# Two layers of gated FFNs around differential attention and a gMLP

A Trainium2 kernel in Tile, and a series of changes to it. Each change is traced through the code, then its result is given.

The kernel keeps the activations transposed in eight resident `x` tiles and runs, for each of two layers, a gated FFN, a mixer (differential attention in the first layer, a gMLP in the second) and a second gated FFN. Large products are three F32R matmuls over high and low halves, those of the weights made by `split`; TensorE accumulates in PSUM banks of the tags `pp`, `ps` and `po`, and ScalarE and VectorE evacuate them. Inside the mixers, `interleave` runs generator tasks against a small time model and so fixes the order in which instructions are emitted, with `after` lists naming what must come first. Tile derives the semaphores and gives each tile a slot of its tag, so `bufs` and the position of the last read decide when a slot can be written again.

## The inputs

The reference program's inputs, by name, type and shape:

~~~text
x: float32 [1, 512, 1024]
ffn1_norm: float32 [2, 1024]
ffn1_w_gate_up: float32 [2, 1024, 5632]
ffn1_w_down: float32 [2, 2816, 1024]
mix_norm: float32 [2, 1024]
ffn2_norm: float32 [2, 1024]
ffn2_w_gate_up: float32 [2, 1024, 5632]
ffn2_w_down: float32 [2, 2816, 1024]
attn_w_in: float32 [1, 1024, 3072]
attn_w_out: float32 [1, 1024, 1024]
attn_q_norm: float32 [1, 64]
attn_k_norm: float32 [1, 64]
attn_lambda_q1: float32 [1, 64]
attn_lambda_k1: float32 [1, 64]
attn_lambda_q2: float32 [1, 64]
attn_lambda_k2: float32 [1, 64]
attn_subln: float32 [1, 128]
gmlp_w_in: float32 [1, 1024, 4096]
gmlp_b_in: float32 [1, 4096]
gmlp_ln_g: float32 [1, 2048]
gmlp_ln_b: float32 [1, 2048]
gmlp_w_s: float32 [1, 8, 128, 128]
gmlp_b_s: float32 [1, 8, 128]
gmlp_w_out: float32 [1, 2048, 1024]
gmlp_b_out: float32 [1, 1024]
~~~

## The kernel

This version passes the check below.

~~~python
import math
from contextlib import ExitStack
import concourse.bass as bass
import concourse.tile as tile
from concourse import mybir
from concourse.masks import make_identity
from concourse._compat import with_exitstack
F32 = mybir.dt.float32
F32R = mybir.dt.float32r
BF16 = mybir.dt.bfloat16
I32 = mybir.dt.int32
AF = mybir.ActivationFunctionType
ALU = mybir.AluOpType
AX = mybir.AxisListType
P = 128
S = 512
NT = S // P
D = 1024
KT = D // P
FF = 2816
FT = FF // P
FH = FT // 2
H = 8
HD = 64
G = 8
RMS_EPS = 1e-6
LN_EPS = 1e-5
LAM_INIT = 0.8 - 0.6 * math.exp(-0.3 * 0)
MASK = -1e30
RSQRT_MAGIC = float(0x5F3759DF)
C_GAIN = 0
C_BOUT = 48
C_SUBLN = 56
C_QN = 57
C_KN = 58
C_BU = 59
C_LAM = 75
N_SMALL = C_LAM + 4 * HD
DOWN_CUT = 6
O_BUFS = 4
U_BUFS = 4
QK_BUFS = 5
BANKS = {"pp": 4, "ps": 3, "po": 1}
HOP = 0.2
END = "end"
@with_exitstack
def kernel_body(
    ctx: ExitStack,
    tc: tile.TileContext,
    xT: bass.AP,
    small: bass.AP,
    gate_up: bass.AP,
    down: bass.AP,
    w_qk: bass.AP,
    w_v: bass.AP,
    w_ao: bass.AP,
    w_gv: bass.AP,
    w_gu: bass.AP,
    w_go: bass.AP,
    w_s: bass.AP,
    b_s: bass.AP,
    b_in: bass.AP,
    ln_g: bass.AP,
    ln_b: bass.AP,
    out: bass.AP,
):
    nc = tc.nc
    const = ctx.enter_context(tc.tile_pool(name="const", bufs=1))
    acts = ctx.enter_context(tc.tile_pool(name="acts", bufs=1))
    wraw = ctx.enter_context(tc.tile_pool(name="wraw", bufs=2))
    wsplit = ctx.enter_context(tc.tile_pool(name="wsplit", bufs=5))
    stat = ctx.enter_context(tc.tile_pool(name="stat", bufs=2))
    psum = ctx.enter_context(tc.tile_pool(name="psum", bufs=8, space=bass.MemoryType.PSUM))
    def bank(name, tag="ps"):
        return psum.tile([P, 512], F32, tag=tag, name=name, bufs=BANKS[tag])
    sm = const.tile([P, N_SMALL], F32, name="sm")
    x = [acts.tile([P, S], F32, name=f"x{k}") for k in range(KT)]
    xh = [acts.tile([P, S], F32R, name=f"xh{k}") for k in range(KT)]
    xl = [acts.tile([P, S], F32R, name=f"xl{k}") for k in range(KT)]
    ident = const.tile([P, P], F32, name="ident")
    make_identity(nc, ident)
    ident_b = const.tile([P, P], BF16, name="ident_b")
    make_identity(nc, ident_b)
    mask_b = const.tile([P, P], BF16, name="mask_b")
    nc.gpsimd.memset(mask_b, 0.0)
    nc.gpsimd.affine_select(
        out=mask_b, in_=mask_b, compare_op=ALU.is_ge, fill=MASK, base=0,
        pattern=[[-1, P]], channel_multiplier=1,
    )
    ones = const.tile([P, P], F32, name="ones")
    nc.vector.memset(ones, 1.0)
    ones_r = const.tile([P, P], F32R, name="ones_r")
    nc.scalar.activation(ones_r, ones, AF.Copy)
    def f32(ap):
        return ap.bitcast(F32)
    def load(src, n, name):
        raw = wraw.tile([P, 2048], F32, tag="raw", name=name)
        nc.sync.dma_start(raw[:, :n], src)
        return raw
    def split(raw, lo, n, name):
        wh = wsplit.tile([P, 1024], F32R, tag="wh", name=name + "h")
        wl = wsplit.tile([P, 1024], F32R, tag="wl", name=name + "l")
        nc.scalar.activation(wh[:, :n], raw[:, lo:lo + n], AF.Copy)
        nc.vector.tensor_tensor(wl[:, :n], raw[:, lo:lo + n], f32(wh[:, :n]), op=ALU.subtract)
        return wh, wl
    def mm3(ps, sh, sl, mh, ml, start, stop):
        nc.tensor.matmul(ps, sh, mh, start=start, stop=False)
        nc.tensor.matmul(ps, sh, ml, start=False, stop=False)
        nc.tensor.matmul(ps, sl, mh, start=False, stop=stop)
    def rsqrt(v, n, name):
        y = stat.tile([P, n], F32, tag=f"rs_y{n}", name=name + "y")
        t = stat.tile([P, n], F32, tag=f"rs_t{n}", name=name + "t")
        nc.vector.tensor_scalar(
            y.bitcast(I32), v.bitcast(I32), -0.5, RSQRT_MAGIC, op0=ALU.mult, op1=ALU.add
        )
        for _ in range(3):
            nc.vector.tensor_tensor(t, y, y, op=ALU.mult)
            nc.vector.scalar_tensor_tensor(t, t, -0.5, v, op0=ALU.mult, op1=ALU.mult)
            nc.vector.scalar_tensor_tensor(y, t, 1.5, y, op0=ALU.add, op1=ALU.mult)
        return y
    class Norm:
        def __init__(self, layer, kind, name):
            self.g0 = C_GAIN + (layer * 3 + kind) * KT
            self.name = name
            self.acc = stat.tile([P, S], F32, tag="sqacc", name=name + "acc", bufs=1)
        def add(self, k):
            self.halves(k)
            self.square(k)
        def halves(self, k):
            g = sm[:, self.g0 + k:self.g0 + k + 1]
            nc.scalar.activation(xh[k], x[k], AF.Copy, scale=g)
            nc.vector.scalar_tensor_tensor(xl[k], x[k], g, f32(xh[k]), op0=ALU.mult, op1=ALU.subtract)
        def square(self, k):
            if k == 0:
                nc.scalar.activation(self.acc, x[k], AF.Square)
            else:
                sq = stat.tile([P, S], F32, tag="sq", name=f"{self.name}sq{k}")
                nc.scalar.activation(sq, x[k], AF.Square)
                nc.vector.tensor_tensor(self.acc, self.acc, sq, op=ALU.add)
        def rstd(self):
            ps = bank(self.name + "ss", "po")
            for n in range(NT):
                nc.tensor.matmul(
                    ps[:, n:n + 1], self.acc[:, n * P:(n + 1) * P], ones[:, 0:1], start=True, stop=True
                )
            v = stat.tile([P, NT], F32, tag="rs_v4", name=self.name + "v")
            nc.vector.tensor_scalar(v, ps[:, :NT], 1.0 / D, RMS_EPS, op0=ALU.mult, op1=ALU.add)
            return rsqrt(v, NT, self.name)
        def rows(self, r):
            rh = stat.tile([P, NT], F32R, tag="rh", name=self.name + "rh")
            rl = stat.tile([P, NT], F32, tag="rl", name=self.name + "rl")
            nc.vector.tensor_scalar(rh, r, 1.0, None, op0=ALU.mult)
            nc.vector.tensor_tensor(rl, r, f32(rh), op=ALU.subtract)
            ps = bank(self.name + "rb", "po")
            for part, half in ((f32(rh), "h"), (rl, "l")):
                dg = stat.tile([P, NT, P], F32R, tag="sq", name=f"{self.name}dg{half}")
                nc.vector.tensor_tensor(
                    dg,
                    ident.unsqueeze(1).broadcast_to([P, NT, P]),
                    part.unsqueeze(2).broadcast_to([P, NT, P]),
                    op=ALU.mult,
                )
                nc.tensor.matmul(
                    ps, ones_r, dg.rearrange("p a b -> p (a b)"), start=(half == "h"), stop=(half == "l")
                )
            rb = stat.tile([P, S], F32, tag="rb", name=self.name + "rbs", bufs=1)
            nc.scalar.activation(rb, ps, AF.Copy)
            return rb
    def begin(norm):
        raw = wraw.tile([P, 2048], F32, tag="raw", name="w0")
        cuts = [(0, 1), (1, 2), (2, 4), (4, 6), (6, 8)]
        for a, b in cuts:
            for k in range(a, b):
                nc.sync.dma_start(x[k], xT[k])
            nc.sync.dma_start(raw[:, a * 256:b * 256], gate_up[0, 0][:, a * 256:b * 256])
        nc.sync.dma_start(sm[:, C_BOUT:], small[:, C_BOUT:])
        parts = [
            [wsplit.tile([P, 1024], F32R, tag=t, name=f"w0{q}{t}") for t in ("wh", "wl")] for q in range(2)
        ]
        for a, b in cuts:
            wh, wl = parts[a // 4]
            src, dst = raw[:, a * 256:b * 256], slice(a % 4 * 256, (a % 4 + b - a) * 256)
            norm.halves(a)
            nc.scalar.activation(wh[:, dst], src, AF.Copy)
            nc.vector.tensor_tensor(wl[:, dst], src, f32(wh[:, dst]), op=ALU.subtract)
            for k in range(a + 1, b):
                norm.halves(k)
        for k in range(KT):
            norm.square(k)
        return parts
    def ffn(layer, which, norm, nxt):
        f = layer * 2 + which
        nm = f"f{f}"
        with ExitStack() as c:
            hp = c.enter_context(tc.tile_pool(name=nm + "h", bufs=1, reuse_waits="tile"))
            tp = c.enter_context(tc.tile_pool(name=nm + "t", bufs=2, reuse_waits="tile"))
            def gated(j, jj, ps):
                gt = tp.tile([P, S], F32, tag="gt", name=f"{nm}g{j}")
                nc.vector.tensor_tensor(gt, ps[0], rb, op=ALU.mult)
                nc.scalar.activation(gt, gt, AF.Silu)
                ut = tp.tile([P, S], F32, tag="ut", name=f"{nm}u{j}")
                nc.vector.tensor_tensor(ut, ps[1], rb, op=ALU.mult)
                nc.vector.tensor_tensor(ut, ut, gt, op=ALU.mult)
                a = hp.tile([P, S], F32R, tag=f"hh{jj}", name=f"{nm}hh{j}")
                b = hp.tile([P, S], F32R, tag=f"hl{jj}", name=f"{nm}hl{j}")
                nc.scalar.activation(a, ut, AF.Copy)
                nc.vector.tensor_tensor(b, ut, f32(a), op=ALU.subtract)
                hh.append(a)
                hl.append(b)
            first = which == 0 and layer == 0
            rb = None
            for half in range(2):
                hh, hl, late = [], [], []
                for jj in range(FH):
                    j = half * FH + jj
                    if first and j == 0:
                        parts = begin(norm)
                    else:
                        raw = load(gate_up[f, j], 2 * D, f"{nm}gu{j}")
                        parts = [split(raw, q * D, D, f"{nm}w{j}{q}") for q in range(2)]
                    ps = [bank(f"{nm}p{j}{u}", "ps" if first and j == 1 else "pp") for u in range(2)]
                    for k in range(KT):
                        wh, wl = parts[k // 4]
                        for u in range(2):
                            c0 = slice((k % 4 * 2 + u) * P, (k % 4 * 2 + u + 1) * P)
                            mm3(ps[u], wh[:, c0], wl[:, c0], xh[k], xl[k], k == 0, k == KT - 1)
                        if rb is None and jj == first:
                            if k == 3:
                                r = norm.rstd()
                            elif k == KT - 1:
                                rb = norm.rows(r)
                    late.append((j, jj, ps))
                    if rb is not None:
                        for unit in late:
                            gated(*unit)
                        late = []
                for m in range(KT):
                    raw = load(down[f, half, m], FH * P, f"{nm}d{half}{m}")
                    parts = [
                        split(raw, 0, DOWN_CUT * P, f"{nm}dw{half}{m}a"),
                        split(raw, DOWN_CUT * P, (FH - DOWN_CUT) * P, f"{nm}dw{half}{m}b"),
                    ]
                    pt = bank(f"{nm}dp{half}{m}", "pp")
                    for k in range(FH):
                        wh, wl = parts[k // DOWN_CUT]
                        c0 = slice((k % DOWN_CUT) * P, (k % DOWN_CUT + 1) * P)
                        mm3(pt, wh[:, c0], wl[:, c0], hh[k], hl[k], k == 0, k == FH - 1)
                    nc.vector.scalar_tensor_tensor(x[m], pt, 0.5, x[m], op0=ALU.mult, op1=ALU.add)
                    if half == 1:
                        if nxt is not None:
                            nxt.add(m)
                        else:
                            nc.sync.dma_start(out[m], x[m])
    class Weights:
        def __init__(self, srcs):
            self.srcs, self.raws, self.parts, self.ready = srcs, {}, {}, {}
        def fetch(self, i):
            if i < len(self.srcs) and i not in self.raws:
                self.raws[i] = load(self.srcs[i][1], 2048, f"{self.srcs[i][0]}r")
        def use(self, p):
            for q in range(p, p + 3):
                if q < 2 * len(self.srcs) and q not in self.parts:
                    self.fetch(q // 2)
                    self.parts[q] = split(self.raws[q // 2], q % 2 * 1024, 1024, f"{self.srcs[q // 2][0]}s{q % 2}")
                    self.ready[q] = yield 0, [("A", 0.95), ("D", 1.14)], False
            self.fetch((p + 2) // 2 + 1)
            yield 0, [], self.ready[p]
    def interleave(tasks):
        done, state, sent, now = {}, {}, {}, 0.0
        clock = {"A": 0.0, "D": 0.0}
        todo = list(tasks)
        while todo:
            best, first = None, None
            for task in todo:
                name, after, gen = task
                if any(d.lstrip("<") not in done for d in after):
                    continue
                at = max([state.get(name, 0.0)] + [done[d] for d in after if d[0] != "<"])
                if at <= now:
                    best = task
                    break
                if first is None or at < first:
                    first = at
            if best is None:
                now = first
                continue
            name, after, gen = best
            try:
                products, chain, wait = gen.send(sent.get(name))
            except StopIteration:
                done[name] = max(now, state.get(name, 0.0))
                todo.remove(best)
                continue
            now += products
            t = now
            for e, d in chain:
                t = max(t + HOP, clock[e]) + d
                clock[e] = t
            sent[name] = t
            if wait == END:
                done[name] = t + HOP
                todo.remove(best)
            else:
                state[name] = t + HOP if wait is True else max(now, wait or 0.0)
    def project(weights, p, nm, norm, rr, taken):
        ps = [bank(f"{nm}p{n}", "pp") for n in range(NT)]
        def products(k, n):
            wh, wl = weights.parts[p + k // 2]
            c0, t0 = slice(k % 2 * 512, (k % 2 + 1) * 512), slice(n * P, (n + 1) * P)
            mm3(ps[n], xh[k][:, t0], xl[k][:, t0], wh[:, c0], wl[:, c0], k == 0, k == KT - 1)
        for k in range(KT - 2):
            if k % 2 == 0:
                yield from weights.use(p + k // 2)
            for n in range(NT):
                products(k, n)
                if n % 2 == 1:
                    yield 1.3, [], False
        if not rr:
            rr["r"] = norm.rstd()
        yield from weights.use(p + 3)
        for n in range(NT):
            products(KT - 2, n)
            products(KT - 1, n)
            yield 1.3, taken(n, ps[n]), False
    def attention(norm, nxt):
        with ExitStack() as c:
            a2 = c.enter_context(tc.tile_pool(name="a2", bufs=2, reuse_waits="tile"))
            kg = const.tile([P, 1], F32, name="kg")
            nc.vector.tensor_scalar(
                kg, sm[:, C_KN:C_KN + 1], sm[:, C_QN:C_QN + 1], HD ** -0.5, op0=ALU.mult, op1=ALU.mult
            )
            sg = const.tile([P, 1], F32, name="sg")
            nc.vector.tensor_scalar(sg, sm[:, C_SUBLN:C_SUBLN + 1], 1.0 - LAM_INIT, None, op0=ALU.mult)
            lq = sm[:, C_LAM:C_LAM + 4 * HD].rearrange("p (a b d) -> p a b d", a=2, b=2)
            lp = const.tile([P, 2, HD], F32, name="lp")
            nc.vector.tensor_tensor(lp, lq[:, :, 0, :], lq[:, :, 1, :], op=ALU.mult)
            ls = const.tile([P, 2], F32, name="ls")
            nc.vector.reduce_sum(ls, lp, axis=AX.X)
            nc.scalar.activation(ls, ls, AF.Exp)
            nlam = const.tile([P, 1], F32, name="nlam")
            nc.vector.tensor_tensor(nlam, ls[:, 1:2], ls[:, 0:1], op=ALU.subtract)
            nc.vector.tensor_scalar(nlam, nlam, -LAM_INIT, None, op0=ALU.add)
            order = [("qk", 0), ("v", 0), ("qk", 1), ("qk", 2), ("qk", 3), ("v", 1)] + [("w", hp) for hp in range(4)]
            srcs, where = [], {}
            for w, i in order:
                where[w, i] = 2 * len(srcs)
                if w == "w":
                    srcs.append((f"aw{i}", w_ao[i]))
                else:
                    srcs += [(f"a{w}{i}{t}", (w_qk if w == "qk" else w_v)[i, t]) for t in range(2)]
            weights = Weights(srcs)
            rr = {}
            qks, ssqs, kts, rqs, vts, ocs, sms, es, ats, ons, outs = {}, {}, {}, {}, {}, {}, {}, {}, {}, {}, {}
            def qk_block(hp):
                nm = f"qk{hp}"
                ssqs[hp] = stat.tile([P, NT, 8], F32, tag="ssq", name=nm + "ssq")
                def taken(n, ps):
                    sq = stat.tile([P, S], F32, tag="sq", name=f"{nm}sq{n}")
                    nc.scalar.activation(sq, ps, AF.Square)
                    qks[hp, n] = a2.tile([P, 512], F32, tag="qk", name=f"{nm}n{n}", bufs=QK_BUFS)
                    nc.scalar.activation(qks[hp, n], ps, AF.Copy)
                    nc.vector.reduce_sum(ssqs[hp][:, n, :], sq.rearrange("p (g d) -> p g d", d=HD), axis=AX.X)
                    return [("A", 1.0), ("D", 0.6)]
                yield from project(weights, where["qk", hp], nm, norm, rr, taken)
            def v_block(b):
                vts[b] = a2.tile([P, NT, 512], F32, tag="vt", name=f"vt{b}", bufs=2)
                def taken(n, ps):
                    nc.scalar.activation(vts[b][:, n, :], ps, AF.Copy, scale=rr["r"][:, n:n + 1])
                    return [("A", 0.6)]
                yield from project(weights, where["v", b], f"v{b}", norm, rr, taken)
            def qk_norm(hp):
                nm = f"qk{hp}"
                if "r2" not in rr:
                    r2 = rr["r2"] = const.tile([P, NT], F32, name="r2")
                    nc.vector.tensor_tensor(r2, rr["r"], rr["r"], op=ALU.mult)
                    nc.vector.tensor_scalar(r2, r2, 1.0 / HD, None, op0=ALU.mult)
                rs = stat.tile([P, NT, 8], F32, tag="rsv", name=nm + "rsv")
                nc.vector.tensor_tensor(
                    rs, ssqs[hp], rr["r2"].unsqueeze(2).broadcast_to([P, NT, 8]), op=ALU.mult
                )
                rsf = rs.rearrange("p a b -> p (a b)")
                nc.vector.tensor_scalar(rsf, rsf, RMS_EPS, None, op0=ALU.add)
                y = rsqrt(rsf, NT * 8, nm)
                rq = rqs[hp] = a2.tile([P, NT, 8], F32, tag="rq", name=nm + "rq", bufs=3)
                nc.vector.tensor_tensor(
                    rq, y.rearrange("p (a b) -> p a b", b=8),
                    rr["r"].unsqueeze(2).broadcast_to([P, NT, 8]), op=ALU.mult,
                )
                yield 0, [("D", 2.8)], True
                for n in range(NT):
                    kk = qks[hp, n][:, 256:512].rearrange("p (g d) -> p g d", d=HD)
                    nc.vector.tensor_tensor(
                        kk, kk, rq[:, n, 4:8].unsqueeze(2).broadcast_to([P, 4, HD]), op=ALU.mult
                    )
                yield 0, [("D", 1.3)], END
            def qk_turn(hp):
                nm = f"qk{hp}"
                kts[hp] = {}
                for j in (0, 2, 1, 3):
                    pt = bank(f"{nm}t{j}")
                    for n in range(NT):
                        nc.tensor.transpose(pt[:, n * P:(n + 1) * P], qks[hp, n][:, j * P:(j + 1) * P], ident)
                    th = a2.tile([P, S], F32R, tag="qk"[j // 2] + "Th", name=f"{nm}Th{j}", bufs=3)
                    tl = a2.tile([P, S], F32R, tag="qk"[j // 2] + "Tl", name=f"{nm}Tl{j}", bufs=3)
                    if j < 2:
                        nc.scalar.activation(th, pt, AF.Copy)
                        nc.vector.tensor_tensor(tl, pt, f32(th), op=ALU.subtract)
                    else:
                        nc.scalar.activation(th, pt, AF.Copy, scale=kg)
                        nc.vector.scalar_tensor_tensor(tl, pt, kg, f32(th), op0=ALU.mult, op1=ALU.subtract)
                    kts[hp][j] = (th, tl)
                    yield 0.44, [("A", 0.57), ("D", 0.69)], END if j == 3 else False
            def scores(h, i):
                hp, hh, nm = h // 2, h % 2, f"a{h}"
                qT, kT, rq = kts[hp][hh], kts[hp][2 + hh], rqs[hp]
                if i == 0:
                    sms[h] = stat.tile([P, 2, NT], F32, tag="sums", name=nm + "sums", bufs=4)
                sums = sms[h]
                L = (i + 1) * P
                ee = []
                pss = [bank(f"{nm}s{i}{cc}") for cc in range(2)]
                rows = [slice(cc * HD, (cc + 1) * HD) for cc in range(2)]
                for a, b in ((0, 0), (0, 1), (1, 0)):
                    for cc in range(2):
                        c0 = rows[cc]
                        nc.tensor.matmul(
                            pss[cc][:, :L], qT[a][c0, i * P:L], kT[b][c0, :L], start=(a + b == 0), stop=False
                        )
                for cc in range(2):
                    nc.tensor.matmul(pss[cc][:, i * P:L], ident_b, mask_b, start=False, stop=True)
                for cc in range(2):
                    ps = pss[cc]
                    mx = stat.tile([P, 2], F32, tag="mx", name=f"{nm}m{i}{cc}", bufs=8)
                    nc.vector.reduce_max(mx[:, 0:1], ps[:, :L], axis=AX.X)
                    sc = rq[:, i, hh * 2 + cc:hh * 2 + cc + 1]
                    nc.vector.tensor_scalar(mx[:, 1:2], mx[:, 0:1], sc, -1.0, op0=ALU.mult, op1=ALU.mult)
                    if cc == 0:
                        e = a2.tile([P, L], F32, tag=f"e{i}", name=f"{nm}e{i}{cc}", bufs=2)
                    else:
                        e = a2.tile([P, S], F32, tag="e", name=f"{nm}e{i}{cc}", bufs=2)[:, :L]
                    nc.scalar.activation(
                        e, ps[:, :L], AF.Exp, bias=mx[:, 1:2], scale=sc, accum_out=sums[:, cc, i:i + 1]
                    )
                    ee.append(e)
                cf = stat.tile([P, 1], F32, tag="cf", name=f"{nm}cf{i}", bufs=8)
                nc.vector.reciprocal(cf, sums[:, 1, i:i + 1])
                nc.vector.tensor_scalar(cf, cf, sums[:, 0, i:i + 1], nlam, op0=ALU.mult, op1=ALU.mult)
                nc.vector.scalar_tensor_tensor(ee[0], ee[1], cf, ee[0], op0=ALU.mult, op1=ALU.add)
                es[h, i] = ee[0]
                yield (
                    0.17 * (i + 1) + 0.16,
                    [("D", 0.7 + 0.27 * i), ("A", 0.86 + 0.22 * i), ("D", 0.4), ("D", 0.25 + 0.13 * i)], END,
                )
            def turn(h, i):
                nm, L = f"a{h}", (i + 1) * P
                e = es.pop((h, i))
                pt = bank(f"{nm}at{i}")
                for j in range(i + 1):
                    nc.tensor.transpose(pt[:, j * P:(j + 1) * P], e[:, j * P:(j + 1) * P], ident)
                at = a2.tile([P, L], F32, tag=f"at{i}", name=f"{nm}atT{i}", bufs=1)
                nc.scalar.activation(at, pt[:, :L], AF.Copy)
                ats[h, i] = at
                yield 0.11 * (i + 1), [("A", 0.25 + 0.09 * i)], END
            def values(h, i):
                at = ats.pop((h, i))
                if i == 0:
                    ocs[h] = bank(f"a{h}o", "po")
                for j in range(i + 1):
                    nc.tensor.matmul(
                        ocs[h][:, i * P:(i + 1) * P], at[:, j * P:(j + 1) * P],
                        vts[h // 4][:, j, h % 4 * P:(h % 4 + 1) * P],
                        start=(j == 0), stop=(j == i),
                    )
                yield 0.22 * (i + 1), [], END
            def head_norm(h):
                nm, sums = f"a{h}", sms.pop(h)
                oc = a2.tile([P, S], F32, tag="on", name=nm + "on", bufs=2)
                nc.scalar.activation(oc, ocs.pop(h), AF.Copy)
                sq = stat.tile([P, S], F32, tag="sq", name=nm + "sq")
                nc.scalar.activation(sq, oc, AF.Square)
                ss = stat.tile([P, NT], F32, tag="oss", name=nm + "ss")
                nc.vector.reduce_sum(ss, sq.rearrange("p (n e) -> p n e", e=P), axis=AX.X)
                yield 0, [("A", 1.0), ("D", 0.6)], True
                r0 = stat.tile([P, NT], F32, tag="or0", name=nm + "r0")
                nc.vector.reciprocal(r0, sums[:, 0, :])
                v = stat.tile([P, NT], F32, tag="ov", name=nm + "v")
                nc.vector.tensor_tensor(v, ss, r0, op=ALU.mult)
                nc.vector.tensor_tensor(v, v, r0, op=ALU.mult)
                nc.vector.tensor_scalar(v, v, 1.0 / P, RMS_EPS, op0=ALU.mult, op1=ALU.add)
                y = rsqrt(v, NT, nm)
                nc.vector.tensor_tensor(y, y, r0, op=ALU.mult)
                on = oc.rearrange("p (n e) -> p n e", e=P)
                nc.vector.tensor_tensor(on, on, y.unsqueeze(2).broadcast_to([P, NT, P]), op=ALU.mult)
                ons[h] = on
                yield 0, [("D", 3.4)], END
            def head_turn(h):
                nm, on = f"a{h}", ons.pop(h)
                pt = bank(nm + "ot")
                for n in range(NT):
                    nc.tensor.transpose(pt[:, n * P:(n + 1) * P], on[:, n, :], ident)
                oh = a2.tile([P, S], F32R, tag="oh", name=nm + "oh", bufs=O_BUFS)
                ol = a2.tile([P, S], F32R, tag="ol", name=nm + "ol", bufs=O_BUFS)
                nc.scalar.activation(oh, pt, AF.Copy, scale=sg)
                nc.vector.scalar_tensor_tensor(ol, pt, sg, f32(oh), op0=ALU.mult, op1=ALU.subtract)
                outs[h] = (oh, ol)
                yield 0.44, [("A", 0.57), ("D", 0.66)], END
            def out_part(hp):
                last = order[-1] == ("w", hp)
                for m in range(KT):
                    p = where["w", hp] + m // 4
                    if m % 4 == 0:
                        yield from weights.use(p)
                    wh, wl = weights.parts[p]
                    pt = bank(f"aop{hp}{m}", "pp")
                    for k in range(2):
                        c0 = slice((m % 4 * 2 + k) * P, (m % 4 * 2 + k + 1) * P)
                        oh, ol = outs[hp * 2 + k]
                        mm3(pt, wh[:, c0], wl[:, c0], oh, ol, k == 0, k == 1)
                    nc.vector.tensor_tensor(x[m], pt, x[m], op=ALU.add)
                    if last:
                        nxt.add(m)
                        yield 1.3, [("D", 0.6), ("A", 1.1), ("D", 1.3)], False
                    else:
                        yield 1.3, [("D", 0.6)], False
            tasks = []
            for hp in range(4):
                after = [f"z{hp}"] + ([f"<s{h}.3" for h in (2 * hp - 4, 2 * hp - 3)] if hp >= 2 else [])
                tasks.append((f"t{hp}", after, qk_turn(hp)))
                tasks.append((f"z{hp}", [f"qk{hp}"], qk_norm(hp)))
                for h in (2 * hp, 2 * hp + 1):
                    for i in range(NT):
                        q = h * NT + i
                        at = lambda d: [f"{(q - d) // NT}.{(q - d) % NT}"] if q >= d else []
                        tasks.append((f"p{h}.{i}", [f"e{h}.{i}", f"v{h // 4}"] + [f"<p{t}" for t in at(1)]
                                      + ([f"<n{h - 1}"] if h >= 1 else []), values(h, i)))
                        tasks.append((f"e{h}.{i}", [f"s{h}.{i}"] + [f"<p{t}" for t in at(NT)]
                                      + [f"<e{t}" for t in at(1)], turn(h, i)))
                        tasks.append((f"s{h}.{i}", [f"t{hp}"] + [f"<e{t}" for t in at(2 * NT)]
                                      + [f"<s{t}" for t in at(1)], scores(h, i)))
                    tasks.append((f"n{h}", [f"p{h}.3"], head_norm(h)))
                    tasks.append((f"o{h}", [f"n{h}"] + ([f"w{(h - O_BUFS) // 2}"] if h >= O_BUFS else []),
                                  head_turn(h)))
            prev = []
            for w, i in order:
                if w == "w":
                    tasks.append((f"w{i}", [f"o{2 * i}", f"o{2 * i + 1}"] + prev, out_part(i)))
                else:
                    tasks.append((f"{w}{i}", prev, qk_block(i) if w == "qk" else v_block(i)))
                prev = [f"{w}{i}"]
            interleave(tasks)
    def gmlp(norm, nxt):
        with ExitStack() as c:
            ap = c.enter_context(tc.tile_pool(name="gp", bufs=1, reuse_waits="tile"))
            a2 = c.enter_context(tc.tile_pool(name="g2", bufs=2, reuse_waits="tile"))
            wT = ap.tile([P, G, P], F32, name="wT")
            nc.sync.dma_start(wT, w_s)
            nc.gpsimd.affine_select(
                out=wT, in_=wT, compare_op=ALU.is_ge, fill=0.0, base=0,
                pattern=[[0, G], [1, P]], channel_multiplier=-1,
            )
            bs = ap.tile([P, G, P], F32, name="bs")
            nc.sync.dma_start(bs, b_s.unsqueeze(0).broadcast_to([P, G, P]))
            v32 = [ap.tile([P, 2 * D], F32, name=f"gv{n}") for n in range(NT)]
            st = ap.tile([P, NT, 4, 6], F32, name="lnst")
            mv = ap.tile([P, NT, 2], F32, name="lnmv")
            order = [("v", b) for b in range(4)] + [("u", c) for c in range(8)]
            order += [("w", 0)] + [("u", c) for c in range(8, 12)] + [("w", 1)]
            order += [("u", c) for c in range(12, 16)] + [("w", 2), ("w", 3)]
            srcs, where, pieces = [], {}, 0
            for w, b in order:
                where[w, b] = pieces
                if w == "u":
                    pieces += 1
                    if b % 2 == 0:
                        srcs.append((f"gu{b}", w_gu[b // 2]))
                else:
                    pieces += 4
                    srcs += [(f"g{w}{b}{t}", (w_gv if w == "v" else w_go)[b, t]) for t in range(2)]
            weights = Weights(srcs)
            rr, us, gts = {}, {}, {}
            def row(src, b, tag):
                t = a2.tile([P, 512], F32, tag=tag, name=f"{tag}{b}", bufs=1)
                nc.sync.dma_start(t, src[:, b * 512:(b + 1) * 512].broadcast_to([P, 512]))
                return t
            def v_block(b):
                br = row(b_in, 4 + b, "bin")
                def taken(n, ps):
                    z = v32[n][:, b * 512:(b + 1) * 512]
                    nc.vector.scalar_tensor_tensor(z, ps, rr["r"][:, n:n + 1], br, op0=ALU.mult, op1=ALU.add)
                    nc.scalar.activation(z, z, AF.Gelu)
                    nc.vector.bn_stats(st[:, n, b, :], z)
                    return [("D", 0.66), ("A", 0.5), ("D", 0.6)]
                yield from project(weights, where["v", b], f"gv{b}", norm, rr, taken)
            def u_tile(c):
                if "rb" not in rr:
                    rr["rb"] = norm.rows(rr["r"])
                yield from weights.use(where["u", c])
                wh, wl = weights.parts[where["u", c]]
                ps = bank(f"gup{c}", "pp")
                for k in range(KT):
                    c0 = slice(k * P, (k + 1) * P)
                    mm3(ps, wh[:, c0], wl[:, c0], xh[k], xl[k], k == 0, k == KT - 1)
                    if k % 2 == 1 and k < KT - 1:
                        yield 1.3, [], False
                ut = us[c] = a2.tile([P, S], F32, tag="gut", name=f"gut{c}", bufs=U_BUFS)
                nc.vector.tensor_tensor(ut, ps, rr["rb"], op=ALU.mult)
                nc.scalar.activation(ut, ut, AF.Gelu, bias=sm[:, C_BU + c:C_BU + c + 1])
                yield 1.3, [("D", 0.6), ("A", 0.6)], END
            def layer_norm():
                for n in range(NT):
                    nc.vector.bn_aggr(mv[:, n, :], st[:, n].rearrange("p a b -> p (a b)"))
                v = stat.tile([P, NT], F32, tag="rs_v4", name="lnv")
                nc.vector.tensor_scalar(v, mv[:, :, 1], LN_EPS, None, op0=ALU.add)
                rr["y"] = rsqrt(v, NT, "ln")
                yield 0, [("D", 4.0)], END
            def affine(b):
                gr, lr = row(ln_g, b, "lng"), row(ln_b, b, "lnb")
                for n in range(NT):
                    vv = v32[n][:, b * 512:(b + 1) * 512]
                    nc.vector.scalar_tensor_tensor(vv, vv, mv[:, n, 0:1], gr, op0=ALU.subtract, op1=ALU.mult)
                    nc.vector.scalar_tensor_tensor(vv, vv, rr["y"][:, n:n + 1], lr, op0=ALU.mult, op1=ALU.add)
                    yield 0, [("D", 1.3)], END if n == NT - 1 else True
            def mix(c):
                b, j, g = c // 4, c % 4, c // 2
                if j == 0:
                    gts[b] = (
                        a2.tile([P, 4, S], F32R, tag="gh", name=f"gh{b}"),
                        a2.tile([P, 4, S], F32R, tag="gl", name=f"gl{b}"),
                    )
                gh, gl = (t[:, j, :] for t in gts[b])
                ps = bank(f"gs{c}")
                for n in range(NT):
                    nc.tensor.matmul(
                        ps[:, n * P:(n + 1) * P], v32[n][:, c * P:(c + 1) * P], wT[:, g, :], start=True, stop=True
                    )
                ut = us.pop(c)
                t = a2.tile([P, S], F32, tag="gst", name=f"gst{c}", bufs=1)
                nc.vector.tensor_tensor(
                    t.rearrange("p (n t) -> p n t", t=P), ps.rearrange("p (n t) -> p n t", t=P),
                    bs[:, g, :].unsqueeze(1).broadcast_to([P, NT, P]), op=ALU.add,
                )
                nc.vector.tensor_tensor(ut, ut, t, op=ALU.mult)
                nc.scalar.activation(gh, ut, AF.Copy)
                nc.vector.tensor_tensor(gl, ut, f32(gh), op=ALU.subtract)
                yield 0.87, [("D", 1.2), ("A", 0.5), ("D", 0.6)], END
            def out_part(b):
                gh, gl = gts[b]
                for m in range(KT):
                    p = where["w", b] + m // 2
                    if m % 2 == 0:
                        yield from weights.use(p)
                    wh, wl = weights.parts[p]
                    pt = bank(f"gop{b}{m}", "pp")
                    for k in range(4):
                        c0 = slice((m % 2 * 4 + k) * P, (m % 2 * 4 + k + 1) * P)
                        mm3(pt, wh[:, c0], wl[:, c0], gh[:, k, :], gl[:, k, :], k == 0, k == 3)
                    if b == 0:
                        nc.vector.scalar_tensor_tensor(
                            x[m], pt, sm[:, C_BOUT + m:C_BOUT + m + 1], x[m], op0=ALU.add, op1=ALU.add
                        )
                    else:
                        nc.vector.tensor_tensor(x[m], pt, x[m], op=ALU.add)
                    if b == 3:
                        nxt.add(m)
                        yield 2.6, [("D", 0.6), ("A", 1.1), ("D", 1.3)], False
                    else:
                        yield 2.6, [("D", 0.6)], False
            tasks = []
            for c in range(16):
                b = c // 4
                tasks.append((f"m{c}", [f"u{c}", f"f{b}"] + ([f"w{b - 2}"] if b >= 2 else []), mix(c)))
                if c % 4 == 3:
                    tasks.append((f"f{b}", ["ln"] + ([f"<m{4 * b - 1}"] if b else []), affine(b)))
            tasks.append(("ln", ["v3"], layer_norm()))
            prev = []
            for w, b in order:
                after = [f"m{c}" for c in range(4 * b, 4 * b + 4)] if w == "w" else []
                if w == "u" and b >= U_BUFS:
                    after = [f"<m{b - U_BUFS}"]
                tasks.append((f"{w}{b}", prev + after, {"v": v_block, "u": u_tile, "w": out_part}[w](b)))
                prev = [f"<{w}{b}"]
            interleave(tasks)
    nc.sync.dma_start(sm[:, :C_BOUT], small[:, :C_BOUT])
    n0 = Norm(0, 0, "n0")
    n1 = Norm(0, 1, "n1")
    ffn(0, 0, n0, n1)
    n2 = Norm(0, 2, "n2")
    attention(n1, n2)
    n3 = Norm(1, 0, "n3")
    ffn(0, 1, n2, n3)
    n4 = Norm(1, 1, "n4")
    ffn(1, 0, n3, n4)
    n5 = Norm(1, 2, "n5")
    gmlp(n4, n5)
    ffn(1, 1, n5, None)
def _layout(i):
    import numpy as np
    f = {k: np.asarray(v) for k, v in i.items()}
    a = {}
    a["xT"] = f["x"][0].T.reshape(KT, P, S)
    gains = np.stack([f["ffn1_norm"], f["mix_norm"], f["ffn2_norm"]], 1)
    cols = [gains.reshape(6 * KT, P).T, f["gmlp_b_out"][0].reshape(KT, P).T, f["attn_subln"][0][:, None]]
    for n in ("attn_q_norm", "attn_k_norm"):
        cols.append(np.concatenate([f[n][0], f[n][0]])[:, None])
    cols.append(f["gmlp_b_in"][0, :2 * D].reshape(16, P).T)
    lam = np.concatenate([f["attn_lambda_" + n][0] for n in ("q1", "k1", "q2", "k2")])
    cols.append(np.broadcast_to(lam, (P, 4 * HD)))
    a["small"] = np.concatenate(cols, 1)
    gu = np.stack([f["ffn1_w_gate_up"], f["ffn2_w_gate_up"]], 1).reshape(4, KT, P, 2, FT, P)
    a["gate_up"] = gu.transpose(0, 4, 2, 1, 3, 5).reshape(4, FT, P, 2 * D)
    dn = np.stack([f["ffn1_w_down"], f["ffn2_w_down"]], 1).reshape(4, 2, FH, P, KT, P)
    a["down"] = dn.transpose(0, 1, 4, 3, 2, 5).reshape(4, 2, KT, P, FH * P)
    def moving(w):
        k, n = w.shape
        w = w.reshape(2, 4, P, n // 512, 512)
        return w.transpose(3, 0, 2, 1, 4).reshape(n // 512, 2, P, 2048)
    w = f["attn_w_in"][0]
    qk = np.stack([w[:, :D].reshape(D, 4, 256), w[:, D:2 * D].reshape(D, 4, 256)], 2)
    a["w_qk"] = moving(qk.reshape(D, 2 * D))
    a["w_v"] = moving(w[:, 2 * D:])
    wo = f["attn_w_out"][0].reshape(4, 2, P, KT, P)
    a["w_ao"] = wo.transpose(0, 2, 3, 1, 4).reshape(4, P, 2048)
    w = f["gmlp_w_in"][0]
    a["w_gv"] = moving(w[:, 2 * D:])
    a["w_gu"] = w[:, :2 * D].reshape(KT, P, 4, 2, 2, P).transpose(2, 3, 1, 4, 0, 5).reshape(8, P, 2048)
    wg = f["gmlp_w_out"][0].reshape(4, 4, P, 2, 4, P)
    a["w_go"] = wg.transpose(0, 3, 2, 4, 1, 5).reshape(4, 2, P, 2048)
    a["w_s"] = f["gmlp_w_s"][0].transpose(2, 0, 1)
    a["b_s"] = f["gmlp_b_s"][0]
    a["b_in"] = f["gmlp_b_in"]
    a["ln_g"] = f["gmlp_ln_g"]
    a["ln_b"] = f["gmlp_ln_b"]
    return {k: np.ascontiguousarray(v) for k, v in a.items()}
_INS = [
    "xT", "small", "gate_up", "down", "w_qk", "w_v", "w_ao", "w_gv", "w_gu", "w_go", "w_s", "b_s",
    "b_in", "ln_g", "ln_b",
]
def kernel(**inputs):
    import numpy as np
    import concourse.bacc as _bacc
    import concourse.tile as _tile
    from concourse import mybir as _mybir
    from concourse.bass_utils import run_bass_kernel_spmd as _run
    laid = _layout(inputs)
    nc = _bacc.Bacc("TRN2", target_bir_lowering=False, num_devices=1)
    arrays, args = {}, []
    for name in _INS:
        a = laid[name]
        arrays[f"in_{name}_dram"] = a
        args.append(nc.dram_tensor(f"in_{name}_dram", a.shape, _mybir.dt.from_np(a.dtype), kind="ExternalInput").ap())
    args.append(nc.dram_tensor("out_dram", (KT, P, S), F32, kind="ExternalOutput").ap())
    with _tile.TileContext(nc) as tc:
        kernel_body(tc, *args)
    r = _run(nc, [arrays], core_ids=[0])
    got = r.results[0]["out_dram"]
    return np.ascontiguousarray(got.reshape(D, S).T)[None]
~~~

## The check

Each version is built for the chip and then run in the instruction-level simulator with its race detector on. The run must end, and the outputs must be finite and agree with the reference within bounds. A version can fail by a data race (a PSUM bank conflict among them), a semaphore race, a deadlock, NaN or inf, wrong values, a read of memory that it has not written, or a refusal by the build. The simulator fills memory that was never written with NaN and refuses most reads of bytes that still belong to an earlier tile. Tile gives a tile its slot at its first write; tiles of one tag take their slots in the order in which the code first writes them, while other ready work may be reordered; a deadlock over slots is found when the kernel is built.

## Change 1, to the kernel above

~~~diff
--- before.py
+++ after.py
@@ -400,8 +400,8 @@
                     pt = bank(f"{nm}t{j}")
                     for n in range(NT):
                         nc.tensor.transpose(pt[:, n * P:(n + 1) * P], qks[hp, n][:, j * P:(j + 1) * P], ident)
-                    th = a2.tile([P, S], F32R, tag="qk"[j // 2] + "Th", name=f"{nm}Th{j}", bufs=3)
-                    tl = a2.tile([P, S], F32R, tag="qk"[j // 2] + "Tl", name=f"{nm}Tl{j}", bufs=3)
+                    th = a2.tile([P, S], F32R, tag=f"qkTh{j}", name=f"{nm}Th{j}", bufs=2)
+                    tl = a2.tile([P, S], F32R, tag=f"qkTl{j}", name=f"{nm}Tl{j}", bufs=2)
                     if j < 2:
                         nc.scalar.activation(th, pt, AF.Copy)
                         nc.vector.tensor_tensor(tl, pt, f32(th), op=ALU.subtract)
~~~

The change gives each of the four transposed query and key tiles in `qk_turn` its own `qkTh{j}` and `qkTl{j}` tag with two slots, in place of three slots shared by each pair. Two things are to be checked: whether the `a2` pool still fits in SBUF beside the pools open around `attention`, and whether all `scores` reads of a pair's tiles precede the reuse of their slots two pairs later.

A `[P, S]` F32R tile takes 512 × 4 bytes, 2 KiB of each partition. The eight new tags with `bufs=2` are 16 slots, 32 KiB; the four old tags with `bufs=3` were 12 slots, 24 KiB. The rest of `a2` is `qk` 10, `vt` 16, `rq` 0.375, `e0` to `e3` 10, `e` 4, `at0` to `at3` 5, `on` 4, and `oh` with `ol` 16 KiB. The pool comes to 97.375 KiB.

Open around it are `acts` with 24 tiles, 48 KiB, `wraw` 16, `wsplit` 40, and `stat` with `const`, about 14.1 once each tile is padded to 32 bytes. The Trainium skill's SBUF page leaves about 208 KiB of a partition after the DMA scratch, so under 90 KiB remain. `a2` is over 7 KiB too large and gets no place.

For the reuse, `t{hp}` lists `<s{h}.3` for both heads of pair `hp - 2`, and scores run in a chain, so all those reads are emitted before the slots' next writes. That place holds, but the build stops at the allocation of `a2`.

Verdict: the build refuses it.

Result: the version was refused by the build.

~~~text
ValueError: Not enough space for pool "a2" with 97.375 kb per partition, max_allocated=0 in MemoryType.SB. There was 89.75 kb per partition left
  Pool allocated at kernel.py:327
  line 753, in kernel: kernel_body(tc, *args)
~~~

## Change 2, to the kernel above

~~~diff
--- before.py
+++ after.py
@@ -400,16 +400,13 @@
                     pt = bank(f"{nm}t{j}")
                     for n in range(NT):
                         nc.tensor.transpose(pt[:, n * P:(n + 1) * P], qks[hp, n][:, j * P:(j + 1) * P], ident)
-                    th = a2.tile([P, S], F32R, tag="qk"[j // 2] + "Th", name=f"{nm}Th{j}", bufs=3)
-                    tl = a2.tile([P, S], F32R, tag="qk"[j // 2] + "Tl", name=f"{nm}Tl{j}", bufs=3)
+                    st = a2.tile([P, S], F32, tag=f"qkT{j}", name=f"{nm}T{j}", bufs=2)
                     if j < 2:
-                        nc.scalar.activation(th, pt, AF.Copy)
-                        nc.vector.tensor_tensor(tl, pt, f32(th), op=ALU.subtract)
+                        nc.scalar.activation(st, pt, AF.Copy)
                     else:
-                        nc.scalar.activation(th, pt, AF.Copy, scale=kg)
-                        nc.vector.scalar_tensor_tensor(tl, pt, kg, f32(th), op0=ALU.mult, op1=ALU.subtract)
-                    kts[hp][j] = (th, tl)
-                    yield 0.44, [("A", 0.57), ("D", 0.69)], END if j == 3 else False
+                        nc.scalar.activation(st, pt, AF.Copy, scale=kg)
+                    kts[hp][j] = st
+                    yield 0.44, [("A", 0.57)], END if j == 3 else False
             def scores(h, i):
                 hp, hh, nm = h // 2, h % 2, f"a{h}"
                 qT, kT, rq = kts[hp][hh], kts[hp][2 + hh], rqs[hp]
@@ -418,26 +415,16 @@
                 sums = sms[h]
                 L = (i + 1) * P
                 ee = []
-                pss = [bank(f"{nm}s{i}{cc}") for cc in range(2)]
-                rows = [slice(cc * HD, (cc + 1) * HD) for cc in range(2)]
-                for a, b in ((0, 0), (0, 1), (1, 0)):
-                    for cc in range(2):
-                        c0 = rows[cc]
-                        nc.tensor.matmul(
-                            pss[cc][:, :L], qT[a][c0, i * P:L], kT[b][c0, :L], start=(a + b == 0), stop=False
-                        )
                 for cc in range(2):
-                    nc.tensor.matmul(pss[cc][:, i * P:L], ident_b, mask_b, start=False, stop=True)
-                for cc in range(2):
-                    ps = pss[cc]
+                    c0 = slice(cc * HD, (cc + 1) * HD)
+                    ps = bank(f"{nm}s{i}{cc}")
+                    nc.tensor.matmul(ps[:, :L], qT[c0, i * P:L], kT[c0, :L], start=True, stop=False)
+                    nc.tensor.matmul(ps[:, i * P:L], ident_b, mask_b, start=False, stop=True)
                     mx = stat.tile([P, 2], F32, tag="mx", name=f"{nm}m{i}{cc}", bufs=8)
                     nc.vector.reduce_max(mx[:, 0:1], ps[:, :L], axis=AX.X)
                     sc = rq[:, i, hh * 2 + cc:hh * 2 + cc + 1]
                     nc.vector.tensor_scalar(mx[:, 1:2], mx[:, 0:1], sc, -1.0, op0=ALU.mult, op1=ALU.mult)
-                    if cc == 0:
-                        e = a2.tile([P, L], F32, tag=f"e{i}", name=f"{nm}e{i}{cc}", bufs=2)
-                    else:
-                        e = a2.tile([P, S], F32, tag="e", name=f"{nm}e{i}{cc}", bufs=2)[:, :L]
+                    e = a2.tile([P, L], F32, tag=f"e{cc}{i}", name=f"{nm}e{i}{cc}", bufs=2 - cc)
                     nc.scalar.activation(
                         e, ps[:, :L], AF.Exp, bias=mx[:, 1:2], scale=sc, accum_out=sums[:, cc, i:i + 1]
                     )
~~~

The change keeps each transposed query and key tile as one F32 tile, forms each score with one F32 product before the mask, and retags the exponential tiles by `cc` and `i`. Two things are to be checked: whether the F32 product and bf16 mask matmul accumulate correctly in one `ps` bank, and whether the single slot of each `e1{i}` tag is released before its next write.

The F32 matmul reads 64 partitions of `qT` and `kT` and writes 128 output partitions and `L` columns of `ps` with `start=True`. The mask matmul writes the last 128 of those columns with `start=False`, from all 128 partitions of `ident_b`. The Trainium skill's PSUM page says that the first flag clears the bank's written bits and overwrites, and that a matmul without it adds where the bit is set, in issue order. PSUM sums in fp32 for either operand dtype. A bank sees one 64-row tile and one full-height matmul, so no two row tiles of one tiling mode write it, and its one mask matmul adds the mask once.

ScalarE writes an `e1{i}` tile, and its only reader is `scalar_tensor_tensor(ee[0], ee[1], cf, ee[0], ...)` in the same `scores` call. That reader needs `cf`, made from this call's `sums` and from `nlam`. The next writer is `scores(h + 1, i)`, four calls on in the `<s` chain, so the slot is released first.

The four `qkT{j}` tags take 16 KiB, and `t{hp}` lists `<s{h}.3` of pair `hp - 2`, the last readers of the slots it writes. With `e1{i}` at 5 KiB, `a2` is 82.375 KiB, inside the roughly 89.9 KiB left.

Verdict: it passes the check.

Result: the version passed the check.

## Change 3, to the kernel above

~~~diff
--- before.py
+++ after.py
@@ -434,10 +434,7 @@
                     nc.vector.reduce_max(mx[:, 0:1], ps[:, :L], axis=AX.X)
                     sc = rq[:, i, hh * 2 + cc:hh * 2 + cc + 1]
                     nc.vector.tensor_scalar(mx[:, 1:2], mx[:, 0:1], sc, -1.0, op0=ALU.mult, op1=ALU.mult)
-                    if cc == 0:
-                        e = a2.tile([P, L], F32, tag=f"e{i}", name=f"{nm}e{i}{cc}", bufs=2)
-                    else:
-                        e = a2.tile([P, S], F32, tag="e", name=f"{nm}e{i}{cc}", bufs=2)[:, :L]
+                    e = a2.tile([P, L], F32, tag=f"e{cc}{i}", name=f"{nm}e{i}{cc}", bufs=2 - cc)
                     nc.scalar.activation(
                         e, ps[:, :L], AF.Exp, bias=mx[:, 1:2], scale=sc, accum_out=sums[:, cc, i:i + 1]
                     )
~~~

The change replaces the two full-width `e` slots for the second exponential in `scores` with one slot of width `L` per `i`, and renames the first exponential's tags. Two things are to be checked: whether the last read of each `e1{i}` tile can finish before the next head writes that tag's only slot, and whether the resulting `a2` pool fits in SBUF with the other open pools.

In `scores(h, i)` ScalarE writes the second exponential, and the only read of it is `scalar_tensor_tensor(ee[0], ee[1], cf, ee[0], ...)`, emitted before the call's `yield`. That read waits on `cf`, made from `nlam` and this call's two `sums` columns. The next tile of `e1{i}` belongs to `scores(h + 1, i)`, four calls later in the chain of `<s` entries. The read needs nothing from that head, so one slot per `i` is enough.

The widths `L` are 128, 256, 384 and 512 columns, 5 KiB together. The first exponential keeps 10 KiB; the second now takes 5 KiB, where two `[P, S]` slots took 4. With `qk` 10, `vt` 16, `rq` 0.375, the transposed tiles 24, `at0` to `at3` 5, `on` 4, and `oh` with `ol` 16, `a2` is 90.375 KiB.

The open pools hold `acts` 48, `wraw` 16, `wsplit` 40, `stat` 10.1 and `const` almost 4, each tile padded to 32 bytes: about 118.1 of the 208 KiB usable. At most 89.9 KiB remain, so the build refuses `a2` by about half a KiB.

Verdict: the build refuses it.

Result: the version was refused by the build.

~~~text
ValueError: Not enough space for pool "a2" with 90.375 kb per partition, max_allocated=0 in MemoryType.SB. There was 89.75 kb per partition left
  Pool allocated at kernel.py:327
  line 750, in kernel: kernel_body(tc, *args)
~~~

## Change 4, on top of change 2

~~~diff
--- before.py
+++ after.py
@@ -424,7 +424,10 @@
                     nc.vector.reduce_max(mx[:, 0:1], ps[:, :L], axis=AX.X)
                     sc = rq[:, i, hh * 2 + cc:hh * 2 + cc + 1]
                     nc.vector.tensor_scalar(mx[:, 1:2], mx[:, 0:1], sc, -1.0, op0=ALU.mult, op1=ALU.mult)
-                    e = a2.tile([P, L], F32, tag=f"e{cc}{i}", name=f"{nm}e{i}{cc}", bufs=2 - cc)
+                    if cc == 0:
+                        e = a2.tile([P, L], F32, tag=f"e{i}", name=f"{nm}e{i}{cc}", bufs=2)
+                    else:
+                        e = a2.tile([P, S], F32, tag="e", name=f"{nm}e{i}{cc}", bufs=2)[:, :L]
                     nc.scalar.activation(
                         e, ps[:, :L], AF.Exp, bias=mx[:, 1:2], scale=sc, accum_out=sums[:, cc, i:i + 1]
                     )
@@ -435,7 +438,7 @@
                 nc.vector.scalar_tensor_tensor(ee[0], ee[1], cf, ee[0], op0=ALU.mult, op1=ALU.add)
                 es[h, i] = ee[0]
                 yield (
-                    0.17 * (i + 1) + 0.16,
+                    0.44 * (i + 1) + 0.12,
                     [("D", 0.7 + 0.27 * i), ("A", 0.86 + 0.22 * i), ("D", 0.4), ("D", 0.25 + 0.13 * i)], END,
                 )
             def turn(h, i):
~~~

The change puts the second exponential of `scores` into two shared full-width `e` slots and raises the tensor-engine time that `scores` reports to `interleave`. Two things are to be checked: whether every read of an `e` tile stays within the `L` columns written for it, and whether the order that `interleave` now emits lets every slot, those of `qk` included, be released for its next first write.

For `cc == 1`, `e` is the view `[:, :L]` of a `[P, S]` tile, and the exponential writes all `L` columns. Its only reader, the `scalar_tensor_tensor` into `ee[0]`, uses that same view. Of the two exponential tiles `turn` reads only `ee[0]`, a `[P, L]` tile, in blocks `j <= i`. No unwritten column is read.

The new time moves `now` and with it the emission order; the `after` lists are those of the version it starts from. The `<s` chain puts each combine before the write two calls later that takes its `e` slot. The write of an `e{i}` tile, in task `s{h}.{i}`, waits on `<e` two heads back, and the two `qkT{j}` slots on `<s{h}.3` of pair `hp - 2`.

`qk` has five slots, so tile `n >= 1` of block `hp` needs the reads by `z{hp-1}` and `t{hp-1}`. Those wait on block `hp - 1` and at most on earlier scores, which rest on earlier `qk` blocks and `("v", 0)`. A waiting copy holds a `pp` bank, while `t`, scores and `turn` use `ps` and `values` uses `po`; no circle closes. `a2` takes 81.375 KiB and fits.

Verdict: it passes the check.

Result: the version passed the check.

## Change 5, to the kernel above

~~~diff
--- before.py
+++ after.py
@@ -426,8 +426,12 @@
                         nc.tensor.matmul(
                             pss[cc][:, :L], qT[a][c0, i * P:L], kT[b][c0, :L], start=(a + b == 0), stop=False
                         )
-                for cc in range(2):
-                    nc.tensor.matmul(pss[cc][:, i * P:L], ident_b, mask_b, start=False, stop=True)
+                for half in range(2):
+                    for cc in range(2):
+                        c0 = rows[cc ^ half]
+                        nc.tensor.matmul(
+                            pss[cc][:, i * P:L], ident_b[c0, :], mask_b[c0, :], start=False, stop=(half == 1)
+                        )
                 for cc in range(2):
                     ps = pss[cc]
                     mx = stat.tile([P, 2], F32, tag="mx", name=f"{nm}m{i}{cc}", bufs=8)
~~~

The change splits each mask matmul in `scores` into two 64-partition matmuls, alternating the halves between the two `pss` banks. Two things are to be checked: whether the two halves of `ident_b` and `mask_b` add the whole mask exactly once to each bank, and whether matmuls on different row groups of the array never write the same `pss` bank at the same time.

`rows[0]` is partitions 0 to 63 and `rows[1]` 64 to 127. `pss[0]` takes `rows[0]` at `half` 0 and `rows[1]` at `half` 1; `pss[1]` takes them the other way round. Half of `ident_b` against the same half of `mask_b` yields those 64 mask rows and zeros elsewhere. All four matmuls have `start=False`, so each bank is given the whole mask exactly once, and that place holds.

The three products into `pss[cc]` use `c0 = rows[cc]`, and the first mask half uses the same row group. At `half` 1 with `cc` 0, the matmul comes from partitions 64 to 127 into `pss[0]`, whose previous mask half came from partitions 0 to 63. Both write columns `i * P:L` on all 128 output partitions.

Between them stands only a matmul into `pss[1]`, and no wait. The Trainium skill's PSUM page says that different row tiles of one tiling mode may not write one bank and quadrant together, and that software must order them. Starting in program order does not make the later matmul wait for the earlier one's end. The two writes race already in `scores(0, 0)`.

Verdict: it fails with a data race.

Result: the version failed with a data race.

~~~text
PsumBankConflict: PSUM bank conflict (core 0): PE WRITE(a0s00_2839) and the earlier PE WRITE(a0s00_2839) both use PSUM bank 4, partitions 0-31, and nothing orders them: the earlier instruction is PE instruction #1768 and engine PE is only synchronized with PE instructions through #1738. PSUM collision: two Tensor Engine matmuls from different row tiles (stationary operands at SBUF partitions 0 and 64, tiling mode 64x128) write the same PSUM bank quadrant (partitions 0-127 and 0-127) without ordering. The PE array runs different row tiles of one tiling mode concurrently; on trn2 this is NRT error 1004 (PSUM_COLLISION) at 4 or more fp32 columns per matmul and silently wrong sums at 1-2 columns. Order the two with a semaphore wait, or put them on different banks. (neuron-cc's scheduler fences such pairs, in a pass concourse does not run; Tile serializes the accesses to each PSUM bank.)
[cut]
~~~
